# A change to a kernel

A Trainium2 kernel in raw Bass. Each change is traced through the code before it is run; then its result is given, and at the end why.

## The inputs

From the reference program:

~~~python
D_MODEL = 1024
BATCH = 1
SEQ = 256
DEPTH = 1
HEAD_DIM = 64
N_HEADS_FOX = 8
N_HEADS_MOBA = 8
FOX_WIDTH = N_HEADS_FOX * HEAD_DIM
MOBA_WIDTH = N_HEADS_MOBA * HEAD_DIM
MIX_WIDTH = FOX_WIDTH + MOBA_WIDTH
IN_WIDTH = 3 * FOX_WIDTH + 3 * MOBA_WIDTH + N_HEADS_FOX
Q_BLOCK = 128
MOBA_BLOCK = 256
MOBA_TOPK = 3
MOBA_Q_CHUNK = 64
NUM_BUCKETS = 32
MAX_DISTANCE = 128
N_EXPERTS = 32
TOP_K = 4
D_EXPERT = D_MODEL
SWIGLU_LIMIT = 7.0
SWIGLU_ALPHA = 1.702
EXPERT_ROW_BLOCK = 128
RMS_EPS = 1e-6
D_FF = 2816
F_GROUPS = 4
F_GROUP_CH = 128
F_WIDTH = F_GROUPS * F_GROUP_CH
DA_HEADS = 4
DA_HEAD_DIM = 64
DA_V_DIM = 2 * DA_HEAD_DIM
QK_WIDTH = DA_HEADS * 2 * DA_HEAD_DIM
V_WIDTH = DA_HEADS * DA_V_DIM
GATE_WIDTH = 2 * D_MODEL
IN_WIDTH_2 = F_WIDTH + 2 * QK_WIDTH + V_WIDTH + GATE_WIDTH
REL_BUCKETS = 32
REL_MAX_DIST = 128
NORM_EPS = 1e-6
SUBLN_EPS = 1e-5
_drawn_inputs = setup_inputs
def setup_inputs(seed=0):
    out = dict(first_inputs(seed))
    for name, value in second_inputs(seed + 1).items():
        if name != "x":
            out[name + "_2"] = value
    return out
def setup_inputs(seed=0):
    import zlib
    import numpy as np
    out = dict(_drawn_inputs(seed))
    spreads = {}
    factors = {'g_post_ffn': 3.39,
     'b_router': 2.841,
     'b_gate_up': 8.0,
     'b_down': 8.0,
     'ffn1_norm_2': 6.884,
     'mix_norm_2': 4.402,
     'lambda_q2_2': 37.52,
     'lambda_k2_2': 200.0,
     'subln_g_2': 179.325,
     'ffn2_norm_2': 29.562,
     'final_norm_2': 22.516,
     'rel_bias_2': 7.101,
     'lambda_k1_2': 4.118}
    for name, (base, spread) in spreads.items():
        noise = np.random.default_rng([zlib.crc32(name.encode()), seed]).standard_normal(out[name].shape)
        drawn = base * np.exp(spread * noise) if base else spread * noise
        out[name] = jnp.asarray(drawn.astype(out[name].dtype))
    for name, factor in factors.items():
        out[name] = (out[name] * factor).astype(out[name].dtype)
    return out
~~~

## The kernel

This version passes the check below. Parts that the changes do not touch are left out, as marked.

~~~python
import math
from contextlib import ExitStack
import concourse.bass as bass
import numpy as np
from concourse import mybir
F32 = mybir.dt.float32
F32R = mybir.dt.float32r
I32 = mybir.dt.int32
U32 = mybir.dt.uint32
ALU = mybir.AluOpType
ACT = mybir.ActivationFunctionType
AX = mybir.AxisListType.X
P = 128
T = 256
TT = T // P
D = 1024
KT = D // P
HALF = 512
DH = 64
NHEAD = 16
NE = 32
TOPK = 4
CH = 32
NCH = T // CH
QUARTERS = P // CH
QC = D // QUARTERS
GR = P
NGR = T // GR
# ... lines 29 to 46 left out
    for tt in range(TT):
# ... lines 48 to 60 left out
def two_blocks(nc, a, const1, const2, out):
    with ExitStack() as ctx:
        def sb(name, cols, parts=P, dt=F32):
            return ctx.enter_context(nc.sbuf_tensor(name, [parts, cols], dt))
# ... lines 65 to 69 left out
        def sem(name):
            if name not in sems:
                sems[name] = ctx.enter_context(nc.semaphore(name))
            return sems[name]
        PS = ctx.enter_context(nc.psum_tensor("PS", [P, 8, HALF], F32))
# ... lines 75 to 77 left out
        XNf = sb("XN", TT * D)
        xn_at = last_address(TT * D)
        XN = XNf[:, :].rearrange("p (t d) -> p t d", t=TT)
# ... lines 81 to 87 stand in the diff
        IOTA = sb("iota", P)
        ONES = sb("ones", P)
        VALS = sb("vals", 32 * 4)
        VC = sb("veccols", 104)
        AB = sb("adacols", 32)
        ST = sb("stats", 96)
        COND = sb("cond", 8)
        CNT = ctx.enter_context(nc.sbuf_tensor("counts", [1, NE + 2], I32))
        toeplitz_dram = nc.dram_tensor("toeplitz_rows", (8, 384), F32, kind="Internal").ap()
        def area(off, *shape, parts=P):
            n = int(np.prod(shape))
            assert off + n <= ARENA_COLS
            v = arena[0:parts, off:off + n]
            if len(shape) == 2:
                v = v.rearrange("p (a b) -> p a b", a=shape[0])
            elif len(shape) == 3:
                v = v.rearrange("p (a b c) -> p a b c", a=shape[0], b=shape[1])
            return v
        ident = K1[:, :]
        ones = ONES[:, :]
        BIAS2 = area(0, 4, TT, T)
        GGF = area(2048, D)
        GGM = area(3072, D)
# ... lines 111 to 114 left out
        V = [area(8192, TT, HALF), area(9216, TT, HALF)]
# ... lines 116 to 124 left out
        MR = [area(10240, D, parts=1), HTf[0:1, 0:D]]
        GB = HTf[:, D:D + 2 * QC].rearrange("p (a b) -> p a b", a=2)
        OH = area(4096, T, parts=NE)
        RB1 = area(4352, 8, parts=NE)
        VROWS = area(4480, P, parts=R_END)
# ... lines 130 to 144 stand in the diff
        ESEL = [area(12288 + CH * j, CH) for j in range(2)]
        WR = area(5120, KT, NE)
        BRR = area(5376, NE, parts=1)
        BDN = area(4096, D, parts=NE)
        GTT = area(5440, T, parts=NE)
        LG = area(5696, TT, NE)
        MK = area(5760, TT, NE)
        RT = area(5824, TT, 64)
# ... lines 153 to 158 left out
        GS = area(4096, KT, T)
# ... lines 160 to 170 left out
        QT2, KT2, V2 = area(8192, 4, T), area(9216, 4, T), area(10240, TT, HALF)
# ... lines 172 to 174 left out
        U2 = XNf[:, 0:1024].rearrange("p (t n) -> p t n", t=TT)
        GF = [XNf[:, 1024:1536], XNf[:, 1536:2048]]
        PD = [area(11264, 2, T), area(11776, 2, T), area(3072, 2, T)]
        PT2 = area(12288, TT, T)
        ON = XNf[:, 0:1024].rearrange("p (t h v) -> p t h v", t=TT, h=4)
        OT = XNf[:, 1024:2048].rearrange("p (h t) -> p h t", h=4)
# ... lines 181 to 183 left out
        ADA, WIN, WOUT, MOE0 = [0, 1, 5, 6, 7, 8], [2, 3, 4], 9, 10
# ... lines 185 to 189 left out
        turn = 0
# ... lines 191 to 203 left out
        def slab_view(g):
            s = slot_of[g]
            return ring[:, s * SLAB:(s + 1) * SLAB].rearrange("p (k n) -> p k n", k=KT)
# ... lines 207 to 231 left out
        def piece_views(p):
            slab, kind, k0, n0 = pieces[p]
# ... lines 234 to 238 left out
        def unit(kind, slab, n0, eng, op, dst, tt=0, gate_tile=None, gate=0, guard=0):
# ... lines 240 to 269 left out
        def ffn_units(base):
            used = [0] * KT
            for j in range(3):
                n = min(KT, FT - j * KT)
                gates = [unit("T", base + 2 * j, t * P, "A", "silu", GS[:, t, :], guard=used[t]) for t in range(n)]
# ... lines 275 to 302 left out
        expert_mm = [sem("gate_mm"), sem("up_mm"), sem("expert_down_mm")]
        slot_full = [sem(f"slot{s}_full") for s in range(SLOTS)]
        def done(e, c=NCH - 1):
            return NCH * e + c + 2
        def before(e, c=0):
            return NCH * e + c + 1
        def g_done(e, g=NGR - 1):
            return NGR * e + g + 2
        def g_before(e, g=0):
            return NGR * e + g + 1
        def slab_wait(eng, g):
            eng.wait_ge(slot_full[slot_of[g]], full_count[g])
        def moe_slab_wait(eng, i, j):
            g = MOE0 + j
            eng.wait_ge(slot_full[g % SLOTS], i * 48 + full_count[g])
        def steps(eng, count, body, counted, n, size, value):
            body(0)
            def level(c):
                if c == n:
                    return
                with eng.If(count > size * c):
                    body(c)
# ... lines 325 to 330 left out
        def chunks(eng, count, e, body, counted):
            steps(eng, count, body, counted, NCH, CH, lambda c: done(e, c))
        def load_count(eng, e):
            return eng.value_load(CNT[0:1, bass.ds(e, 1)], min_val=0, max_val=T)
        def groups(eng, count, e, body, counted):
# ... lines 336 to 351 stand in the diff
                if g == MOE0 + 1:
                    sp.wait_ge(sem("piece_mm"), PIECES0)
                elif g == WOUT2:
                    sp.wait_ge(sem("piece_mm"), down_done[0])
                elif prev is not None:
                    if MOE0 <= prev < FF1:
                        m = prev - MOE0
                        sp.wait_ge(expert_mm[m % 3], done(m // 3))
                    else:
                        sp.wait_ge(*release[prev])
                m = g - MOE0
                src = expert_source(m, m // 3) if MOE0 <= g < FF1 else sources[g]
                dst = slab_view(g)[:, 0:src.shape[1], 0:src.shape[2]]
# ... lines 365 to 367 left out
            with nc.allow_non_contiguous_dma(reason="a few small vectors"):
# ... lines 369 to 382 left out
                small(BDN, a["b_down"][0], "bdn_in")
                small(BGU[0:NE], a["b_gate_up"][0], "bgu_in")
                pos = a["positions_2"]
                small(POS_RAW[:, 0:T], bass.AP(tensor=pos.tensor, offset=pos.offset, ap=[[0, P], [1, T]]), "pos_in")
                small(POS_RAW[:, T:NP], pos.rearrange("o (t p) -> p (o t)", p=P), "pos_in")
            load(WOUT + SLOTS)
            with sp.Fori(0, NE // 4 - 1) as i:
                for j in range(12):
                    sp.wait_ge(expert_mm[j % 3], i * (4 * NCH) + done(j // 3))
# ... lines 392 to 394 left out
                    sp.dma_start(slab_view(g), expert_source(m, e)).then_inc(slot_full[g % SLOTS], 16)
# ... lines 396 to 403 left out
            for tt in range(TT):
                sp.wait_ge(sem("result_ready"), tt + 1)
                sp.dma_start(out[0, tt * P:(tt + 1) * P, :], XN[:, tt, :]).then_inc(sem("stored"), 16)
# ... lines 407 to 461 left out
        def _(act):
# ... lines 463 to 466 left out
            def f(out_, in_, func=ACT.Copy, **kw):
                return nc.scalar.activation(out_, in_, func, **kw)
# ... lines 469 to 501 left out
            def norm(k, scale, bias):
                for tt in range(TT):
# ... lines 504 to 507 left out
                    f(XN[:, tt, :], X[:, tt, :], ACT.Square, accum_out=ST[:, tt:tt + 1]).then_inc(sem("norm_ssq"), 1)
                    act.wait_ge(sem("norm_ms"), TT * k + tt + 1)
                    f(ST[:, 4 + tt:5 + tt], ST[:, 2 + tt:3 + tt], ACT.Sqrt).then_inc(sem("norm_root"), 1)
# ... lines 511 to 530 left out
                if k == 0:
                    for half in range(2):
                        act.wait_ge(sem("ht_A"), 2 * half + 2)
                        act.wait_ge(sem("ht_D"), 2 * half + 2)
# ... lines 535 to 543 stand in the diff
            act.wait_ge(sem("veccols"), 1)
            f(COND[:, :], VC[:, 0:8], ACT.Sigmoid).then_inc(sem("cond_sig"), 1)
            norm(0, AB[:, 8:16], AB[:, 0:8])
# ... lines 547 to 551 left out
            for t in range(NHEAD + 2):
                if t < NHEAD:
# ... lines 554 to 559 left out
                    f(PR[b][:, 0:P], PS[:, bank, 0:P], ACT.Exp, bias=ST[:, 16 + 2 * b:17 + 2 * b],
                      accum_out=ST[:, 22 + 2 * b:23 + 2 * b])
                    f(PR[b][:, P:3 * P], PS[:, bank, P:3 * P], ACT.Exp, bias=ST[:, 17 + 2 * b:18 + 2 * b],
                      accum_out=ST[:, 23 + 2 * b:24 + 2 * b]).then_inc(sem("att_exp"), 1)
# ... lines 564 to 573 left out
            for tt in range(TT):
                act.wait_ge(sem("router_max"), tt + 1)
                f(RT[:, tt, 16:20], RT[:, tt, 0:4], ACT.Exp, bias=RT[:, tt, 24:25],
                  accum_out=RT[:, tt, 25:26]).then_inc(sem("router_exp"), 1)
# ... lines 578 to 623 stand in the diff
            split_until(down_done[0] + 2)
            load_root()
            norm(3, VC[:, R_MN:R_MN + 8], None)
            copy_units(m2[0], m3[0])
            act.wait_ge(sem("lam_dots"), 1)
            f(ST[0:1, 76:78], ST[0:1, 74:76], ACT.Exp).then_inc(sem("lam_exp"), 1)
# ... lines 630 to 632 left out
            for t in range(8 + 2):
# ... lines 634 to 639 left out
                if t < 8:
# ... lines 641 to 647 left out
                    for c in range(2):
                        ins = f(PD[b][:, c, :], PS[:, b, c * T:(c + 1) * T], ACT.Exp,
                                bias=ST[:, 16 + 2 * b + c:17 + 2 * b + c],
                                accum_out=ST[:, 22 + 2 * b + c:23 + 2 * b + c])
# ... lines 652 to 654 left out
            for s in range(8):
                f(area(11264 + s * P, P), PS[:, 4 + s // 4, (s % 4) * P:(s % 4 + 1) * P], ACT.Square,
                  accum_out=ST[:, 40 + s:41 + s]).then_inc(sem("sub_ssq"), 1)
            act.wait_ge(sem("sub_ms"), 1)
            f(ST[:, 56:64], ST[:, 48:56], ACT.Sqrt).then_inc(sem("sub_root"), 1)
            act.wait_ge(sem("sub_turned"), 2)
            f(OT[:, 2:4, :], PS[:, 1, :].rearrange("p (h t) -> p h t", h=2), scale=ST[:, 73:74]).then_inc(sem("sub_sb"), 1)
# ... lines 662 to 667 left out
        def _(pe):
            mm = nc.tensor.matmul
# ... lines 670 to 713 left out
            def by_token(lhs, g, s):
                w = slab_view(g)
                for tt in range(TT):
                    for h in range(2):
                        for k in range(KT):
                            ins = mm(PS[:, 4 + 2 * tt + h, :], lhs[:, k, tt * P:(tt + 1) * P],
                                     w[:, k, h * HALF:(h + 1) * HALF], start=k == 0, stop=k == KT - 1,
                                     skip_group_check=True)
# ... lines 722 to 734 left out
            def ada_cols(part):
# ... lines 736 to 740 left out
                row = MR[part > 1]
# ... lines 742 to 754 left out
            nc.tensor.transpose(PS[:, 7, 0:R_END], VROWS, ident[0:R_END, 0:R_END]).then_inc(sem("vec_mm"), 1)
            pe.wait_ge(sem("oh_in"), 32)
            mm(PS[0:8, 5, 0:T], RB1, OH, start=True, stop=True).then_inc(sem("trow_mm"), 1)
            pe.wait_ge(sem("cond"), 1)
            pe.wait_ge(sem("ones"), 1)
# ... lines 760 to 787 left out
            for t in range(NHEAD + 3):
# ... lines 789 to 807 left out
                if t >= 3:
# ... lines 809 to 815 left out
                    mm(y[:, P:T], V[kind][:, 0, col:col + DH], pt[:, P:2 * P], start=True, stop=False)
                    mm(y[:, P:T], V[kind][:, 1, col:col + DH], pt[:, 2 * P:3 * P], start=False,
                       stop=True).then_inc(sem("att_mixed"), 1)
                if 2 <= t < NHEAD + 2:
# ... lines 820 to 823 left out
                    for n in range(3):
                        ins = nc.tensor.transpose(PS[:, 2 + h % 2, n * P:(n + 1) * P], PR[h % 3][:, n * P:(n + 1) * P], ident)
# ... lines 826 to 832 left out
            for tt in range(TT):
                for k in range(KT):
                    mm(PS[:, 4, tt * NE:(tt + 1) * NE], HT[:, k, tt * P:(tt + 1) * P], WR[:, k, :], start=k == 0, stop=False)
                ins = mm(PS[:, 4, tt * NE:(tt + 1) * NE], ones[0:1, :], BRR, start=False, stop=True)
            ins.then_inc(sem("router_mm"), 1)
            for tt in range(TT):
                for h in range(2):
                    for k in range(4):
                        ins = nc.tensor.transpose(PS[:, 2 * tt + h, k * P:(k + 1) * P], HT[:, 4 * h + k, tt * P:(tt + 1) * P], ident)
                    ins.then_inc(sem("htok_mm"), 1)
            pe.wait_ge(sem("chosen"), 1)
            mm(PS[:, 5, 0:NE], TRI[:, 0, 0:P], MK[:, 0, :], start=True, stop=True)
            mm(PS[:, 5, NE:2 * NE], TRI[:, 0, P:T], MK[:, 0, :], start=True, stop=False)
            mm(PS[:, 5, NE:2 * NE], TRI[:, 1, P:T], MK[:, 1, :], start=False, stop=True)
            mm(PS[0:1, 5, 2 * NE:3 * NE], ones[:, 0:1], MK[:, 0, :], start=True, stop=False)
            mm(PS[0:1, 5, 2 * NE:3 * NE], ones[:, 0:1], MK[:, 1, :], start=False, stop=True).then_inc(sem("rank_mm"), 1)
            for tt in range(TT):
                ins = nc.tensor.transpose(PS[0:NE, 6, tt * P:(tt + 1) * P], GT[:, tt, 0:NE], ident)
            ins.then_inc(sem("gates_mm"), 1)
            pe.wait_ge(sem("gates_sb"), 1)
# ... lines 853 to 875 stand in the diff
                if bias is not None:
                    col0, selector = bias
                    for t in range(QUARTERS):
                        mm(PS[CH * t:CH * (t + 1), bank, 0:QC], selector, BGU[:, col0 + t * QC:col0 + (t + 1) * QC],
                           start=True, stop=False)
                for k in range(KT):
                    for t in range(QUARTERS):
# ... lines 883 to 961 stand in the diff
                    for n, p in enumerate(slab_pieces):
                        kt0, h = KT * j + n // 2 * 2, n % 2
                        tok_piece(p, (HH, HL), kt0, lambda tt: 4 + 2 * tt + h, kt0 == 0, kt0 == FT - 2)
# ... lines 965 to 972 left out
            for g in range(5):
                if g < 4:
                    if g >= 2:
                        pe.wait_ge(sem("four_pos_sb"), g - 1)
                    for st in range(TT):
                        ins = mm(PS[:, 4 + g % 2, :], U2[:, st, g * P:(g + 1) * P], CS[:, st, :], start=st == 0, stop=st == 1)
                    ins.then_inc(sem("four_pos_mm"), 1)
                if g >= 1:
# ... lines 981 to 984 left out
                    for c in range(2):
                        ins = mm(PS[:, 6 + h % 2, 0:T], CC[:, c, :], GF[h % 2][:, c * T:(c + 1) * T], start=c == 0, stop=c == 1)
# ... lines 987 to 989 left out
            mm(PS[:, 7, 0:1], ones[0:1, :], ST[0:1, 79:80], start=True, stop=True).then_inc(sem("lam_mm"), 1)
            def scores(t, c):
                h, qt, bank = t // 2, t % 2, PS[:, t % 3, c * T:(c + 1) * T]
                mm(bank, QT2[DH * c:DH * c + DH, h, qt * P:(qt + 1) * P], KT2[DH * c:DH * c + DH, h, :],
                   start=True, stop=False)
                return mm(bank, ident, BIAS2[:, h, qt, :], start=False, stop=True)
# ... lines 996 to 1046 left out
        def _(dve):
# ... lines 1048 to 1053 left out
            def stt(out_, in0, scalar, in1, op0, op1):
                return v.scalar_tensor_tensor(out=out_, in0=in0, scalar=scalar, in1=in1, op0=op0, op1=op1)
# ... lines 1056 to 1096 left out
            def row_scale(k, tt):
                n = TT * k + tt + 1
                dve.wait_ge(sem("norm_ssq"), n)
                v.tensor_scalar(ST[:, 2 + tt:3 + tt], ST[:, tt:tt + 1], 1.0 / D, 1e-6, ALU.mult, ALU.add).then_inc(sem("norm_ms"), 1)
                dve.wait_ge(sem("norm_root"), n)
                link(v.reciprocal(ST[:, 6 + tt:7 + tt], ST[:, 4 + tt:5 + tt]))
            def norm(k, scale, bias, add=None):
                for tt in range(TT):
                    if add is not None:
                        add(tt)
                    row_scale(k, tt)
                    v.tensor_scalar(XN[:, tt, :], X[:, tt, :], ST[:, 6 + tt:7 + tt], None, ALU.mult).then_inc(sem("xn"), 1)
# ... lines 1109 to 1114 left out
                if k >= 2:
                    if k != 3:
                        split_until(split[0] + 1)
                    for kt in range(KT):
                        dve.wait_ge(sem("ht_high"), KT * (k - 2) + (kt | 1) + 1)
                        stt(HTL[:, kt, :], PS[:, kt // 2, (kt % 2) * T:(kt % 2 + 1) * T], scale[:, kt:kt + 1],
                            HTH[:, kt, :], ALU.mult, ALU.subtract).then_inc(sem("ht_low"), 1)
                    return
                for kt in (0, 1, 4, 5):
# ... lines 1124 to 1127 left out
                    else:
                        ins = v.tensor_scalar(HT[:, kt, :], src, scale[:, kt:kt + 1], bias[:, kt:kt + 1], ALU.mult, ALU.add)
# ... lines 1130 to 1132 left out
                        dve.wait_ge(sem("ht1_high"), half + 1)
                        ks = slice(half * KT // 2, (half + 1) * KT // 2)
                        v.tensor_tensor(HTL[:, ks, :], HT[:, ks, :], HTH1[:, ks, :], ALU.subtract).then_inc(sem("ht1_low"), 1)
# ... lines 1136 to 1149 stand in the diff
                def add(tt):
                    if tt == 0 and n is not None:
                        dve.wait_ge(sem("first_rows_mm"), n)
                    else:
                        dve.wait_ge(sem(whole), count)
                    for h in range(2):
                        xs = X[:, tt, h * HALF:(h + 1) * HALF]
                        ins = stt(xs, PS[:, 4 + 2 * tt + h, :], weight, xs, ALU.mult, ALU.add)
                    ins.then_inc(sem("x_ver"), 1)
                return add
            def ada_row(part, gb):
                dve.wait_ge(sem("ada_rows_mm"), part + 1)
                for t in range(QUARTERS):
                    r = MR[part > 1][:, t * QC:(t + 1) * QC]
                    src = PS[CH * t:CH * t + 1, 6, 0:QC]
                    if gb is None:
                        ins = v.tensor_copy(r, src)
                    else:
                        dve.wait_ge(sem("gb_in"), gb)
                        b, g = (GB[CH * t:CH * t + 1, n, :] for n in range(2))
                        link(v.tensor_tensor(b, src, b, ALU.add))
                        ins = v.tensor_tensor(r, b, g, ALU.mult)
                ins.then_inc(sem("ada_row"), 1)
            def ada_cols(part):
# ... lines 1174 to 1177 left out
                ins = v.tensor_tensor(dst, PS[:, 7, 0:8], bias, ALU.add)
                if part in (1, 4):
                    link(ins)
                    g = VC[:, R_GPM:R_GPM + 8] if part == 1 else VC[:, R_GPF:R_GPF + 8]
                    ins = stt(dst, dst, 1.0, g, ALU.add, ALU.mult)
                ins.then_inc(sem("ada_cols"), 1)
            def gg_half(part, h):
                dve.wait_ge(sem("spread_mm"), 1 + h + (2 if part == 5 else 0))
                gg = GGM if part == 2 else GGF
                v.tensor_copy(gg[:, h * HALF:(h + 1) * HALF], PS[:, 7, :]).then_inc(sem("gg_half"), 1)
            v.memset(ones, 1.0).then_inc(sem("ones"), 1)
# ... lines 1189 to 1202 left out
            stt(FEX[:, 0, :], PS[:, 7, 0:16], 0.0, FEX[:, 1, :], ALU.max, ALU.subtract).then_inc(sem("forget_abs"), 1)
            dve.wait_ge(sem("forget_exp"), 1)
            v.tensor_scalar(FEX[:, 2, :], FEX[:, 2, :], 1.0, None, ALU.add).then_inc(sem("forget_one"), 1)
# ... lines 1206 to 1242 left out
            for tt in range(TT):
# ... lines 1244 to 1251 left out
                for k in range(TOPK):
                    ix, g = r[:, 8 + k:9 + k], r[:, 20 + k:21 + k]
                    if k == 0:
                        v.tensor_scalar(MK[:, tt, :], IOTA[:, 0:NE], ix, None, ALU.is_equal)
                        link(v.tensor_scalar(GT[:, tt, 0:NE], IOTA[:, 0:NE], ix, g, ALU.is_equal, ALU.mult))
                    else:
                        link(stt(MK[:, tt, :], IOTA[:, 0:NE], ix, MK[:, tt, :], ALU.is_equal, ALU.add))
                        link(v.tensor_scalar(r[:, 32:64], IOTA[:, 0:NE], ix, g, ALU.is_equal, ALU.mult))
                        link(v.tensor_tensor(GT[:, tt, 0:NE], GT[:, tt, 0:NE], r[:, 32:64], ALU.add))
            v.memset(GT[:, :, NE:NE + 1], 0.0)
            v.memset(CNT[0:1, NE:NE + 2], 0)
            v.memset(POS, -1000.0).then_inc(sem("chosen"), 1)
            for h in range(2):
                dve.wait_ge(sem("htok_mm"), 1 + h)
                v.tensor_copy(XN[:, 0, h * HALF:(h + 1) * HALF], PS[:, h, :]).then_inc(sem("htok_D"), 1)
# ... lines 1267 to 1269 left out
            link(stt(POS[:, 0, :, 0:NE], rank, 999.0, MK, ALU.add, ALU.mult))
            link(v.tensor_scalar(POS[:, 0, :, 0:NE], POS[:, 0, :, 0:NE], -1000.0, None, ALU.add))
            for g in range(1, NGR):
                v.tensor_scalar(POS[:, g, :, 0:NE], POS[:, 0, :, 0:NE], -float(GR * g), None, ALU.add)
            v.tensor_copy(CNT[0:1, 0:NE], PS[0:1, 5, 2 * NE:3 * NE]).then_inc(sem("routed"), 1)
            dve.wait_ge(sem("gates_mm"), 1)
            v.tensor_copy(GTT, PS[0:NE, 6, 0:T]).then_inc(sem("gates_sb"), 1)
            dve.wait_ge(sem("pos_in"), 32)
            v.tensor_scalar(POS_HI, POS_RAW, 16, None, ALU.arith_shift_right)
# ... lines 1279 to 1285 stand in the diff
                def body(g):
                    for tt in range(TT):
                        ins = v.tensor_scalar(SEL[g][:, tt, :], IOTA[:, 0:GR], POS[:, g, tt, bass.ds(e, 1)], None,
# ... lines 1289 to 1305 stand in the diff
                        dve.wait_ge(sem("gated"), before(e, c))
                        v.tensor_scalar(GC, PS[:, c % 2, 0:QC], 7.0, None, ALU.min).then_inc(sem("gate_min"), 1)
                        dve.wait_ge(sem("sig"), done(e, c))
# ... lines 1309 to 1342 stand in the diff
                                    ALU.is_equal).then_inc(sem("bias2"), 1)
                    dve.wait_ge(sem("bias2"), e * 2 + 2)
                    for h in range(4):
                        acc = BIAS2[:, h, :, :].rearrange("p a b -> p (a b)")
                        ins = stt(acc, BKM, VALS[:, bass.ds(e * 4 + h, 1)], acc, ALU.mult, ALU.add)
                    ins.then_inc(sem("bias2"), 1)
# ... lines 1349 to 1355 left out
            for j in range(2):
                link(v.tensor_tensor(LAMR[:, 2 * j, :], LAMR[:, 2 * j, :], LAMR[:, 2 * j + 1, :], ALU.mult))
                ins = v.tensor_reduce(ST[0:1, 74 + j:75 + j], LAMR[:, 2 * j, :], AX, ALU.add)
            ins.then_inc(sem("lam_dots"), 1)
            dve.wait_ge(sem("lam_exp"), 1)
            link(v.tensor_tensor(ST[0:1, 78:79], ST[0:1, 76:77], ST[0:1, 77:78], ALU.subtract))
            v.tensor_scalar(ST[0:1, 79:80], ST[0:1, 78:79], -1.0, -LAMBDA_INIT, ALU.mult, ALU.add).then_inc(sem("lam_row"), 1)
# ... lines 1363 to 1368 left out
            link(v.tensor_copy(ST[:, 72:73], PS[:, 7, 0:1]))
            for t in range(8 + 1):
                if t < 8:
                    b = t % 3
                    m = ST[:, 16 + 2 * b:18 + 2 * b]
# ... lines 1374 to 1376 left out
                if t >= 1:
# ... lines 1378 to 1380 left out
                    link(v.reciprocal(r, ST[:, 22 + 2 * (s % 3):24 + 2 * (s % 3)]))
                    link(v.tensor_scalar(pr[:, 1, :], pr[:, 1, :], r[:, 1:2], ST[:, 72:73], ALU.mult, ALU.mult))
                    stt(pr[:, 0, :], pr[:, 0, :], r[:, 0:1], pr[:, 1, :], ALU.mult, ALU.add).then_inc(sem("diff_norm"), 1)
            dve.wait_ge(sem("sub_ssq"), 8)
            v.tensor_scalar(ST[:, 48:56], ST[:, 40:48], 1.0 / P, 1e-5, ALU.mult, ALU.add).then_inc(sem("sub_ms"), 1)
            dve.wait_ge(sem("sub_root"), 1)
            link(v.reciprocal(ST[:, 64:72], ST[:, 56:64]))
            for qt in range(TT):
                for h in range(4):
                    ins = v.tensor_scalar(ON[:, qt, h, :], PS[:, 4 + qt, h * P:(h + 1) * P],
                                          ST[:, 64 + 4 * qt + h:65 + 4 * qt + h], None, ALU.mult)
                ins.then_inc(sem("sub_norm"), 1)
            dve.wait_ge(sem("sub_turned"), 1)
            v.tensor_scalar(OT[:, 0:2, :], PS[:, 0, :].rearrange("p (h t) -> p h t", h=2), ST[:, 73:74], None,
                            ALU.mult).then_inc(sem("sub_sb_D"), 1)
            for j in range(KT):
# ... lines 1397 to 1400 left out
                v.tensor_tensor(MT[:, j, :], MG[:, 0:T], MG[:, T:2 * T], ALU.add).then_inc(sem("merged"), 1)
# ... lines 1402 to 1404 left out
            add = add_result(0.5, None, "piece_mm", down_done[1])
            for tt in range(TT):
                add(tt)
# ... lines 1408 to 1410 left out
                stt(XN[:, tt, :], X[:, tt, :], ST[:, 6 + tt:7 + tt], FNR, ALU.mult, ALU.mult).then_inc(sem("result_ready"), 1)
NAMES = ["x", "c", "w_ada", "b_ada", "g_pre_mix", "g_post_mix", "w_in", "b_forget", "rel_bias", "w_out", "g_pre_ffn",
         "g_post_ffn", "w_router", "b_router", "w_gate_up", "b_gate_up", "w_down", "b_down", "positions_2",
         "rel_bias_2", "ffn1_norm_2", "ffn1_wg_2", "ffn1_wu_2", "ffn1_wd_2", "mix_norm_2", "w_in_2", "lambda_q1_2",
         "lambda_k1_2", "lambda_q2_2", "lambda_k2_2", "subln_g_2", "w_fourier_out_2", "w_attn_out_2", "w_out_2",
         "ffn2_norm_2", "ffn2_wg_2", "ffn2_wu_2", "ffn2_wd_2", "final_norm_2"]
# ... lines 1417 to 1423 stand in the diff
           for n, x in arrays.items()}
    out = nc.dram_tensor("out", (1, T, D), F32, kind="ExternalOutput").ap()
    two_blocks(nc, aps, aps["tables"], aps["fourier_tables"], out)
    r = run_bass_kernel_spmd(nc, [{"in_" + n: x for n, x in arrays.items()}], core_ids=[0])
    return r.results[0]["out"]
~~~

## The check

Each version is built for the chip and then run in the instruction-level simulator with its race detector on. The run must end, and the outputs must be finite and agree with the reference within bounds. A version can fail by a data race, a semaphore race, a deadlock, NaN or inf, wrong values, a read of memory that it has not written, or a refusal by the build. The simulator fills memory that was never written with NaN and refuses most reads of bytes that still belong to an earlier tile. The race detector takes semaphore waits and drains, with what follows from them, as order. Queue order serves between TensorE's matmuls and transposes, except in the row-tile case below; on another engine it does not order a compute instruction's write after an earlier compute instruction's read, whatever the distance. It also counts as data races, when nothing orders them, two engines on one PSUM bank and 32-partition quadrant, reads included; two matmuls from different row tiles of one tiling mode into one bank and quadrant; and two Pool instructions in which different Q7 cores both read or both write the same 16 partitions, the cores being counted from each operand's start partition. A wait on an engine's compute instruction covers its earlier compute instructions. Most reads of SBUF or PSUM bytes last written under another tensor's name are refused, padding included.

## Change 1, to the kernel above

~~~diff
--- before.py
+++ after.py
@@ -81,7 +81,7 @@
         HTf = sb("HT", KT * T)
         ht_at = last_address(KT * T)
         HT = HTf[:, :].rearrange("p (k t) -> p k t", k=KT)
-        ARENA_COLS = 13270
+        ARENA_COLS = 16512
         arena = sb("arena", ARENA_COLS)
         arena_at = last_address(ARENA_COLS)
         K1 = sb("ident", P)
@@ -130,15 +130,14 @@
         BK = area(12752, TT, T)
         FEX = area(10240, 3, 16)
         MIXT = XNf[:, :].rearrange("p (k t) -> p k t", k=KT)
-        YS = area(3072, NGR, D)
-        GA = [area(5120 + QC * c, QC) for c in range(NCH)]
-        HIDT = [area(5120 + QC * c, 2, P) for c in range(NCH)]
+        GA = [area(3072 + QC * c, QC) for c in range(NCH)]
+        HID = [area(5120 + QC * c, KT, CH) for c in range(NCH)]
+        SG = [area(13272 + QC * c, TT, P) for c in range(NCH)]
+        SGT = [area(13272 + QC * c, T) for c in range(NCH)]
         BGU = area(7168, 2 * D)
-        XTE = [HTf[:, 1024 * g:1024 * (g + 1)].rearrange("p (k j) -> p k j", k=KT) for g in range(NGR)]
+        XTE = [HTf[:, QC * c:QC * (c + 1)].rearrange("p (k j) -> p k j", k=KT) for c in range(NCH)]
         SEL = [area(9216 + 256 * g, TT, GR) for g in range(NGR)]
         GC, SIG, UC = (area(9728 + QC * j, QC) for j in range(3))
-        SG = [area(10496 + 256 * g, TT, GR) for g in range(NGR)]
-        SGT = [area(11008 + 256 * g, T) for g in range(NGR)]
         POS = area(11520, NGR, TT, 33)
         GT = area(11652, TT, 33)
         BKM = area(11776, TT * T)
@@ -336,16 +335,27 @@
             steps(eng, count, body, counted, NGR, GR, lambda g: g_done(e, g))
         def last_piece(u):
             return next(n for n in (PIECES0, PIECES1, len(pieces)) if u["pieces"][-1] < n) - 1
-        def result_tile(c, t):
-            r = CH * (c % (GR // CH))
-            return YS[r:r + CH, c // (GR // CH), QC * t:QC * (t + 1)]
+        def turned(chunk):
+            return chunk.rearrange("p (i k) -> p k i", k=KT)
+        def spot(c):
+            o = CH * (c % (GR // CH))
+            return IOTA[:, o:o + CH].rearrange("p (o j) -> p o j", o=1).to_broadcast([P, QUARTERS, CH])
+        def total(tt, t):
+            return PS[:, 4 + t, QC * tt:QC * (tt + 1)]
+        def total_half(k, tt, h):
+            if k == 0:
+                return PS[:, 4 + 2 * tt + h, :]
+            return PS[:, 4 + 2 * h:6 + 2 * h, QC * tt:QC * (tt + 1)]
+        def half_row(k, row, h):
+            r = row[:, h * HALF:(h + 1) * HALF]
+            return r if k == 0 else r.rearrange("p (a b) -> p a b", a=2)
         block = ctx.enter_context(nc.Block())
         @block.sync
         def _(sp):
             def expert_source(m, e):
                 if m % 3 == 2:
-                    return a["w_down"][0, bass.ds(e, 1)].rearrange("o (k p) n -> p (o k) n", p=P)
-                w = a["w_gate_up"][0, bass.ds(e, 1)].rearrange("o (k p) n -> p (o k) n", p=P)
+                    return a["w_down"][0, bass.ds(e, 1)].rearrange("o (p k) n -> p (o k) n", p=P)
+                w = a["w_gate_up"][0, bass.ds(e, 1)].rearrange("o (p k) n -> p (o k) n", p=P)
                 return w[:, :, (m % 3) * D:(m % 3 + 1) * D]
             def load(g):
                 prev = slab_before[g]
@@ -535,9 +545,11 @@
                         ks = slice(half * KT // 2, (half + 1) * KT // 2)
                         f(HTH1[:, ks, :], HT[:, ks, :]).then_inc(sem("ht1_high"), 1)
             def post_norm(k):
-                for b in range(4):
-                    f(XNf[:, b * HALF:(b + 1) * HALF], PS[:, 4 + b, :], ACT.Square,
-                      accum_out=ST[:, 8 + b:9 + b]).then_inc(sem("post_ssq"), 1)
+                for tt in range(TT):
+                    for h in range(2):
+                        b = 2 * tt + h
+                        f(half_row(k, XN[:, tt, :], h), total_half(k, tt, h), ACT.Square,
+                          accum_out=ST[:, 8 + b:9 + b]).then_inc(sem("post_ssq"), 1)
                 for tt in range(TT):
                     act.wait_ge(sem("post_ms"), TT * k + tt + 1)
                     f(ST[:, 14 + tt:15 + tt], ST[:, 12 + tt:13 + tt], ACT.Sqrt).then_inc(sem("post_root"), 1)
@@ -578,46 +590,28 @@
             for h in range(2):
                 act.wait_ge(sem("htok_mm"), 3 + h)
                 f(XN[:, 1, h * HALF:(h + 1) * HALF], PS[:, 2 + h, :]).then_inc(sem("htok_A"), 1)
-            for s in ("sig", "xt_sb", "hidt_sb", "sgt_sb", "y_A"):
+            for s in ("sig", "sgt_sb", "y_A"):
                 act.sem_inc(sem(s), 1)
             act.wait_ge(sem("routed"), 1)
-            def gathered(e):
-                def body(g):
-                    act.wait_ge(sem("xt_mm"), g_done(e, g))
-                    f(XTE[g], PS[:, 0:2, :].rearrange("p b (k j) -> p (b k) j", k=KT // 2)).then_inc(sem("xt_sb"), 1)
-                return body
-            n0 = act.value_load(CNT[0:1, 0:1], min_val=0, max_val=T)
-            groups(act, n0, 0, gathered(0), [sem("xt_sb")])
             with act.Fori(0, NE // 4) as i:
                 for q in range(4):
                     e = i * 4 + q
-                    n = load_count(act, e) if q == 0 else nn
+                    n = load_count(act, e)
                     def gate(c):
                         act.wait_ge(sem("gate_min"), done(e, c))
                         act.wait_ge(sem("gated"), before(e, c))
                         f(SIG, GC, ACT.Sigmoid, scale=1.702).then_inc(sem("sig"), 1)
                     chunks(act, n, e, gate, [sem("sig")])
-                    nn = load_count(act, e + 1)
-                    act.wait_ge(sem("up_mm"), done(e))
-                    groups(act, nn, e + 1, gathered(e + 1), [sem("xt_sb")])
-                    act.wait_ge(sem("combined"), g_before(e))
-                    def selections(g):
-                        act.wait_ge(sem("sgt_mm"), g_done(e, g))
-                        f(SGT[g], PS[:, 3, 0:T]).then_inc(sem("sgt_sb"), 1)
-                    groups(act, n, e, selections, [sem("sgt_sb")])
-                    def turn(c):
-                        act.wait_ge(sem("hidt_mm"), done(e, c))
-                        f(HIDT[c], PS[:, 2 + c % 2, 0:2 * P].rearrange("p (k j) -> p k j", k=2)).then_inc(sem("hidt_sb"), 1)
-                    chunks(act, n, e, turn, [sem("hidt_sb")])
+                    def selections(c):
+                        act.wait_ge(sem("sgt_mm"), done(e, c))
+                        f(SGT[c], PS[:, c % 2, 0:T]).then_inc(sem("sgt_sb"), 1)
+                    chunks(act, n, e, selections, [sem("sgt_sb")])
                     def result(c):
                         act.wait_ge(sem("expert_down_mm"), done(e, c))
-                        for t in (2, 3):
-                            ins = f(result_tile(c, t), PS[CH * t:CH * (t + 1), c % 2, 0:QC])
-                        ins.then_inc(sem("y_A"), 1)
-                    act.wait_ge(sem("y_zero"), 1)
+                        f(GA[c], PS[:, 2 + c % 2, 0:QC]).then_inc(sem("y_A"), 1)
                     chunks(act, n, e, result, [sem("y_A")])
             load_root()
-            act.wait_ge(sem("combined"), g_done(NE - 1))
+            act.wait_ge(sem("combined"), done(NE - 1))
             post_norm(1)
             norm(2, VC[:, R_F1:R_F1 + 8], None)
             copy_units(m1[0], m2[0])
@@ -853,23 +847,24 @@
             pe.wait_ge(sem("routed"), 1)
             pe.wait_ge(sem("bdn_in"), 16)
             for tt in range(TT):
-                for h in range(2):
-                    ins = mm(PS[:, 4 + 2 * tt + h, :], GTT[:, tt * P:(tt + 1) * P], BDN[:, h * HALF:(h + 1) * HALF],
-                             start=True, stop=False, skip_group_check=True)
+                for t in range(QUARTERS):
+                    ins = mm(total(tt, t), GTT[:, tt * P:(tt + 1) * P], BDN[:, t * QC:(t + 1) * QC],
+                             start=tt == 0, stop=False, skip_group_check=True)
             ins.then_inc(sem("bias_out_mm"), 1)
-            for s in ("xt_mm", "gate_mm", "up_mm", "hidt_mm", "sgt_mm", "expert_down_mm", "combined"):
+            for s in ("xt_mm", "gate_mm", "up_mm", "sgt_mm", "expert_down_mm", "combined"):
                 pe.sem_inc(sem(s), 1)
             pe.wait_ge(sem("htok_A"), 2)
             pe.wait_ge(sem("htok_D"), 2)
             def gather(e):
-                def body(g):
-                    pe.wait_ge(sem("sel"), g_done(e, g))
-                    if g:
-                        pe.wait_ge(sem("xt_sb"), g_done(e, g - 1))
-                    for k in range(KT):
-                        for tt in range(TT):
-                            ins = mm(PS[:, k // 4, (k % 4) * GR:(k % 4 + 1) * GR], XN[:, tt, k * P:(k + 1) * P],
-                                     SEL[g][:, tt, :], start=tt == 0, stop=tt == 1)
+                def body(c):
+                    pe.wait_ge(sem("sel"), g_done(e, c // (GR // CH)))
+                    if c >= 2:
+                        pe.wait_ge(sem("xt_sb"), done(e, c - 2))
+                    o = CH * (c % (GR // CH))
+                    for tt in range(TT):
+                        for t in range(QUARTERS):
+                            ins = mm(PS[CH * t:CH * (t + 1), c % 2, 0:QC], SEL[c // (GR // CH)][:, tt, o:o + CH],
+                                     XN[:, tt, t * QC:(t + 1) * QC], start=tt == 0, stop=tt == 1)
                     ins.then_inc(sem("xt_mm"), 1)
                 return body
             def quarters(bank, lhs, w, bias=None):
@@ -883,79 +878,63 @@
                         ins = mm(PS[CH * t:CH * (t + 1), bank, 0:QC], lhs(k), w[:, k, t * QC:(t + 1) * QC],
                                  start=bias is None and k == 0, stop=k == KT - 1)
                 return ins
-            def slots(c):
-                o = CH * (c % (GR // CH))
-                return lambda k: XTE[c // (GR // CH)][:, k, o:o + CH]
             pe.wait_ge(sem("bgu_in"), 16)
             pe.wait_ge(sem("bgu_zero"), 2)
             n0 = pe.value_load(CNT[0:1, 0:1], min_val=0, max_val=T)
-            groups(pe, n0, 0, gather(0), [sem("xt_mm")])
+            chunks(pe, n0, 0, gather(0), [sem("xt_mm")])
             with pe.Fori(0, NE // 4) as i:
                 for q in range(4):
                     e = i * 4 + q
                     n, nn = (load_count(pe, e), load_count(pe, e + 1)) if q == 0 else (nn, n_after)
                     moe_slab_wait(pe, i, 3 * q)
                     pe.wait_ge(sem("esel"), e + 1)
-                    pe.wait_ge(sem("y_D"), before(e))
-                    pe.wait_ge(sem("y_A"), before(e))
-                    pe.wait_ge(sem("xt_sb"), g_done(e))
                     def gate(c):
+                        pe.wait_ge(sem("xt_sb"), done(e, c))
                         if c >= 2:
                             pe.wait_ge(sem("gate_min"), done(e, c - 2))
-                        quarters(c % 2, slots(c), slab_view(MOE0 + 3 * q), (0, ESEL[q % 2])).then_inc(sem("gate_mm"), 1)
+                        quarters(c % 2, lambda k: XTE[c][:, k, :], slab_view(MOE0 + 3 * q),
+                                 (0, ESEL[q % 2])).then_inc(sem("gate_mm"), 1)
+                    pe.wait_ge(sem("xt_sb"), done(e))
                     chunks(pe, n, e, gate, [sem("gate_mm")])
                     moe_slab_wait(pe, i, 3 * q + 1)
-                    pe.wait_ge(sem("hidt_sb"), before(e))
-                    pe.wait_ge(sem("sgt_sb"), g_before(e))
+                    pe.wait_ge(sem("y_A"), before(e))
                     def up(c):
                         if c >= 2:
                             pe.wait_ge(sem("up_clip"), done(e, c - 2))
-                        quarters(2 + c % 2, slots(c), slab_view(MOE0 + 3 * q + 1), (D, ESEL[q % 2])).then_inc(sem("up_mm"), 1)
+                        quarters(2 + c % 2, lambda k: XTE[c][:, k, :], slab_view(MOE0 + 3 * q + 1),
+                                 (D, ESEL[q % 2])).then_inc(sem("up_mm"), 1)
                     chunks(pe, n, e, up, [sem("up_mm")])
                     pe.wait_ge(sem("gate_min"), done(e))
-                    groups(pe, nn, e + 1, gather(e + 1), [sem("xt_mm")])
+                    def selections(c):
+                        pe.wait_ge(sem("sel_gates"), done(e, c))
+                        if c >= 2:
+                            pe.wait_ge(sem("sgt_sb"), done(e, c - 2))
+                        for tt in range(TT):
+                            ins = nc.tensor.transpose(PS[:, c % 2, tt * P:(tt + 1) * P], SG[c][:, tt, :], ident)
+                        ins.then_inc(sem("sgt_mm"), 1)
+                    chunks(pe, n, e, selections, [sem("sgt_mm")])
+                    pe.wait_ge(sem("sgt_sb"), done(e))
+                    chunks(pe, nn, e + 1, gather(e + 1), [sem("xt_mm")])
+                    moe_slab_wait(pe, i, 3 * q + 2)
                     pe.wait_ge(sem("up_clip"), done(e))
-                    def selections(g):
-                        pe.wait_ge(sem("sel_gates"), g_done(e, g))
-                        if g:
-                            pe.wait_ge(sem("sgt_sb"), g_done(e, g - 1))
-                        for tt in range(TT):
-                            ins = nc.tensor.transpose(PS[:, 3, tt * P:(tt + 1) * P], SG[g][:, tt, :], ident)
-                        ins.then_inc(sem("sgt_mm"), 1)
-                    groups(pe, n, e, selections, [sem("sgt_mm")])
-                    def turn(c):
+                    def down(c):
                         pe.wait_ge(sem("hid"), done(e, c))
-                        if c == 1:
-                            pe.wait_ge(sem("sgt_sb"), g_done(e))
                         if c >= 2:
-                            pe.wait_ge(sem("hidt_sb"), done(e, c - 2))
-                        for j in range(2):
-                            ins = nc.tensor.transpose(PS[:, 2 + c % 2, j * P:(j + 1) * P], GA[c][:, j * P:(j + 1) * P], ident)
-                        ins.then_inc(sem("hidt_mm"), 1)
-                    chunks(pe, n, e, turn, [sem("hidt_mm")])
-                    moe_slab_wait(pe, i, 3 * q + 2)
-                    pe.wait_ge(sem("xt_sb"), g_done(e + 1))
-                    def down(c):
-                        pe.wait_ge(sem("hidt_sb"), done(e, c))
-                        if c >= 2:
-                            pe.wait_ge(sem("y_D"), done(e, c - 2))
                             pe.wait_ge(sem("y_A"), done(e, c - 2))
-                        quarters(c % 2, lambda k: HIDT[c][:, k % 2, (k // 2) * CH:(k // 2 + 1) * CH],
+                        quarters(2 + c % 2, lambda k: HID[c][:, k, :],
                                  slab_view(MOE0 + 3 * q + 2)).then_inc(sem("expert_down_mm"), 1)
                     chunks(pe, n, e, down, [sem("expert_down_mm")])
                     if q < 3:
                         n_after = load_count(pe, e + 2)
-                    def combine(g):
-                        last = GR // CH * (g + 1) - 1
-                        pe.wait_ge(sem("sgt_sb"), g_done(e, g))
-                        pe.wait_ge(sem("y_D"), done(e, last))
-                        pe.wait_ge(sem("y_A"), done(e, last))
+                    def combine(c):
+                        pe.wait_ge(sem("sgt_sb"), done(e, c))
+                        pe.wait_ge(sem("y_A"), done(e, c))
                         for tt in range(TT):
-                            for h in range(2):
-                                ins = mm(PS[:, 4 + 2 * tt + h, :], SGT[g][:, tt * P:(tt + 1) * P],
-                                         YS[:, g, h * HALF:(h + 1) * HALF], start=False, stop=False, skip_group_check=True)
+                            for t in range(QUARTERS):
+                                ins = mm(total(tt, t), SGT[c][CH * t:CH * (t + 1), tt * P:(tt + 1) * P],
+                                         GA[c][CH * t:CH * (t + 1), :], start=False, stop=False, skip_group_check=True)
                         ins.then_inc(sem("combined"), 1)
-                    groups(pe, n, e, combine, [sem("combined")])
+                    chunks(pe, n, e, combine, [sem("combined")])
             def down_products(b):
                 for j, slab_pieces in enumerate(down_pieces[b]):
                     pe.wait_ge(sem("hid_low"), FT * b + min(FT, KT * (j + 1)))
@@ -1136,14 +1115,13 @@
             def post_norm(k, gg):
                 for tt in range(TT):
                     m, r = ST[:, 12 + tt:13 + tt], ST[:, 88 + tt:89 + tt]
-                    dve.wait_ge(sem("post_ssq"), 4 * k + 2 * tt + 2)
+                    dve.wait_ge(sem("post_ssq"), 8 if k else 2 * tt + 2)
                     link(v.tensor_tensor(m, ST[:, 8 + 2 * tt:9 + 2 * tt], ST[:, 9 + 2 * tt:10 + 2 * tt], ALU.add))
                     v.tensor_scalar(m, m, 1.0 / D, 1e-6, ALU.mult, ALU.add).then_inc(sem("post_ms"), 1)
                     dve.wait_ge(sem("post_root"), TT * k + tt + 1)
                     link(v.reciprocal(r, ST[:, 14 + tt:15 + tt]))
                     for h in range(2):
-                        ins = stt(XN[:, tt, h * HALF:(h + 1) * HALF], PS[:, 4 + 2 * tt + h, :], r,
-                                  gg[:, h * HALF:(h + 1) * HALF], ALU.mult, ALU.mult)
+                        ins = stt(half_row(k, XN[:, tt, :], h), total_half(k, tt, h), r, half_row(k, gg, h), ALU.mult, ALU.mult)
                     link(ins)
                     v.tensor_tensor(X[:, tt, :], X[:, tt, :], XN[:, tt, :], ALU.add).then_inc(sem("x_ver"), 1)
             def add_result(weight, n, whole, count):
@@ -1279,7 +1257,7 @@
             link(v.tensor_scalar(POS_LO, POS_RAW, 65535, None, ALU.bitwise_and))
             v.tensor_copy(POS_HF, POS_HI)
             v.tensor_copy(POS_LF, POS_LO).then_inc(sem("pos_parts"), 1)
-            for s in ("sel", "gate_min", "gated", "up_clip", "hid", "sel_gates", "y_D", "bias2"):
+            for s in ("sel", "gate_min", "gated", "up_clip", "product", "hid", "sel_gates", "xt_sb", "bias2"):
                 dve.sem_inc(sem(s), 1)
             dve.wait_ge(sem("routed"), 1)
             def select(e):
@@ -1289,17 +1267,34 @@
                                               ALU.is_equal)
                     ins.then_inc(sem("sel"), 1)
                 return body
+            def spread(e):
+                def body(c):
+                    dve.wait_ge(sem("xt_mm"), done(e, c))
+                    v.transpose(XTE[c], turned(PS[:, c % 2, 0:QC])).then_inc(sem("xt_sb"), 1)
+                return body
             n0 = dve.value_load(CNT[0:1, 0:1], min_val=0, max_val=T)
             groups(dve, n0, 0, select(0), [sem("sel")])
             v.tensor_scalar(ESEL[0], ones[:, 0:CH], ident[:, 0:1], None, ALU.mult).then_inc(sem("esel"), 1)
             dve.wait_ge(sem("bias_out_mm"), 1)
-            v.memset(YS, 0.0).then_inc(sem("y_zero"), 1)
-            dve.wait_ge(sem("y_zero"), 1)
+            chunks(dve, n0, 0, spread(0), [sem("xt_sb")])
             with dve.Fori(0, NE // 4) as i:
                 for q in range(4):
                     e = i * 4 + q
                     n = load_count(dve, e) if q == 0 else nn
-                    dve.wait_ge(sem("expert_down_mm"), before(e))
+                    dve.wait_ge(sem("combined"), before(e))
+                    def gates(c):
+                        for tt in range(TT):
+                            ins = v.tensor_scalar(SG[c][:, tt, :].rearrange("p (o j) -> p o j", o=QUARTERS), spot(c),
+                                                  POS[:, c // (GR // CH), tt, bass.ds(e, 1)], GT[:, tt, bass.ds(e, 1)],
+                                                  ALU.is_equal, ALU.mult)
+                        ins.then_inc(sem("sel_gates"), 1)
+                    chunks(dve, n, e, gates, [sem("sel_gates")])
+                    dve.wait_ge(sem("up_mm"), before(e))
+                    v.tensor_scalar(ESEL[(q + 1) % 2], ones[:, 0:CH], ident[:, bass.ds(e + 1, 1)], None,
+                                    ALU.mult).then_inc(sem("esel"), 1)
+                    dve.wait_ge(sem("xt_mm"), done(e))
+                    nn = load_count(dve, e + 1)
+                    groups(dve, nn, e + 1, select(e + 1), [sem("sel")])
                     def gate(c):
                         dve.wait_ge(sem("gate_mm"), done(e, c))
                         dve.wait_ge(sem("sig"), before(e, c))
@@ -1309,34 +1304,18 @@
                         dve.wait_ge(sem("gate_min"), done(e, c))
                         v.tensor_tensor(GA[c], GC, SIG, ALU.mult).then_inc(sem("gated"), 1)
                     chunks(dve, n, e, gate, [sem("gate_min"), sem("gated")])
-                    dve.wait_ge(sem("up_mm"), before(e))
-                    v.tensor_scalar(ESEL[(q + 1) % 2], ones[:, 0:CH], ident[:, bass.ds(e + 1, 1)], None,
-                                    ALU.mult).then_inc(sem("esel"), 1)
-                    dve.wait_ge(sem("xt_mm"), g_done(e))
-                    nn = load_count(dve, e + 1)
-                    groups(dve, nn, e + 1, select(e + 1), [sem("sel")])
-                    def gates(g):
-                        for tt in range(TT):
-                            ins = v.tensor_scalar(SG[g][:, tt, :], IOTA[:, 0:GR], POS[:, g, tt, bass.ds(e, 1)],
-                                                  GT[:, tt, bass.ds(e, 1)], ALU.is_equal, ALU.mult)
-                        ins.then_inc(sem("sel_gates"), 1)
-                    dve.wait_ge(sem("sgt_mm"), g_before(e))
-                    groups(dve, n, e, gates, [sem("sel_gates")])
                     def up(c):
                         dve.wait_ge(sem("up_mm"), done(e, c))
                         dve.wait_ge(sem("hid"), before(e, c))
                         v.tensor_scalar(UC, PS[:, 2 + c % 2, 0:QC], 7.0, -7.0, ALU.min, ALU.max).then_inc(sem("up_clip"), 1)
                         dve.wait_ge(sem("up_clip"), done(e, c))
                         dve.wait_ge(sem("gated"), done(e, c))
-                        stt(GA[c], UC, 1.0, GA[c], ALU.add, ALU.mult).then_inc(sem("hid"), 1)
-                    chunks(dve, n, e, up, [sem("up_clip"), sem("hid")])
-                    dve.wait_ge(sem("combined"), g_before(e))
-                    def result(c):
-                        dve.wait_ge(sem("expert_down_mm"), done(e, c))
-                        for t in (0, 1):
-                            ins = v.tensor_copy(result_tile(c, t), PS[CH * t:CH * (t + 1), c % 2, 0:QC])
-                        ins.then_inc(sem("y_D"), 1)
-                    chunks(dve, n, e, result, [sem("y_D")])
+                        stt(GA[c], UC, 1.0, GA[c], ALU.add, ALU.mult).then_inc(sem("product"), 1)
+                        dve.wait_ge(sem("product"), done(e, c))
+                        v.transpose(HID[c], turned(GA[c])).then_inc(sem("hid"), 1)
+                    chunks(dve, n, e, up, [sem("up_clip"), sem("product"), sem("hid")])
+                    dve.wait_ge(sem("up_mm"), done(e))
+                    chunks(dve, nn, e + 1, spread(e + 1), [sem("xt_sb")])
                     dve.wait_ge(sem("buckets_ready"), 1)
                     dve.wait_ge(sem("bias2"), e * 2 + 1)
                     v.tensor_scalar(BKM, BK.rearrange("p a b -> p (a b)"), IOTA[:, bass.ds(e, 1)], None,
@@ -1417,7 +1396,7 @@
 def kernel(**inputs):
     import concourse.bacc as bacc
     from concourse.bass_utils import run_bass_kernel_spmd
-    nc = bacc.Bacc("TRN2", target_bir_lowering=False, num_devices=1)
+    nc = bacc.Bacc("TRN2", target_bir_lowering=False, num_devices=1, dynamic_dma_scratch_size=4096)
     arrays = {n: np.ascontiguousarray(inputs[n]) for n in NAMES}
     arrays["tables"], arrays["fourier_tables"] = tables()
     aps = {n: nc.dram_tensor("in_" + n, x.shape, mybir.dt.from_np(x.dtype), kind="ExternalInput").ap()
~~~

### Trace

1. Hunks in order.
- ARENA_COLS goes from 13270 to 16512.
- YS, HIDT, the old SG/SGT are dropped. GA moves to 3072..5119, HID is at 5120..7167, SG and SGT share 13272..15319, and XTE becomes eight 256-column chunks of HT.
- Helpers `turned`, `spot`, `total`, `total_half`, `half_row` replace `result_tile`. Expert weights load as `(p k)`.
- ACT: `post_norm` uses the new halves. The gathered, turn and y_zero parts go. `selections` reads bank c%2, `result` reads bank 2+c%2, and the final wait is `done(NE - 1)`.
- PE: bias products go to `total`, the gather is per chunk, the selections move earlier, and down/combine are per chunk, combine with 32-row operands.
- DVE: `post_ssq` waits for 8, the initial increments change, `spread`, early `gates`, `product` and the transpose to HID are new, and y_D is gone.
- Bacc gets `dynamic_dma_scratch_size=4096`.

2. Space. The printed tensors in columns are: HT 2048, XN 2048, arena 16512, ident, iota, ones and vals 128 each, 104, 32, 96, 8 and 34. X as [128, TT, D] is 2048. The `i * 48` per 12 slabs means 3 fills of 16 per slot, so there are 4 slots of 8192 columns, 32768. The sum is 56210 columns, 224840 bytes. The limit is just under 229376 - 4096 = 225280, leaving less than 440 bytes. The old sum was 211872 against about 212,800, so the account is consistent. X and the ring stand in left-out lines. Pool-queue DMAs, which use the smaller scratch, would also be there and are not guessed at.

3. Does DVE's 32×32 transpose give the layout that the weights have? The gather puts slot j, feature 256t+n at partition 32t+j. `turned` reads n = 8i+k as [p, k, i]. Block k of quadrant t then gives partition 32t+i, position j, feature 256t+8i+k = 8p+k. The load `o (p k) n -> p (o k) n` puts row 8p+k at [p, k]. First (p=0,k=0) is row 0, middle (p=37,k=3) is 299, last (127,7) is 1023. HID from GA has the same form and w_down the same load. The operands are fp32 [128, 8, 32] on both sides, PSUM read and SBUF write, which VectorE may do. The Trainium skill gives DVE transpose as 32×32 blocks; it does not state a limit on a stepped source.

4. Do the accumulation flags hold? In the gather, tt=0 starts each of the four quadrants of bank c%2, and tt=1 adds. The skill's PSUM page clears bits per bank × quadrant, so t=1 does not disturb t=0. For the bias, bank 4+t gets tt=0 with start, which clears the whole bank, then tt=1 without start overwrites columns 256..511. Combine adds with the bits set in both halves.

5. Row tiles. Combine uses `SGT[c][CH * t:CH * (t + 1), ...]` and the same rows of GA, so row tile t writes only bank 4+t. Tiles 0..3 never share a bank. But the bias products with GTT (32 rows, row tile 0) wrote banks 5..7 too; does something separate them? DVE waits `bias_out_mm` 1 before `spread(0)`, which raises `xt_sb`, and PE waits `xt_sb` done(0) before the first gate. That is a semaphore order well ahead of combine. Starts at 0/32/64/96 are legal tile positions.

6. SG content. `spot(c)` repeats IOTA[o:o+32] four times with o = 32(c%4), and POS uses group c//4. c=5 gives group 1, o=32, hence slots 160..191. The transpose places slot j at rows 32t+j for each t, matching GA's rows. `total` gets feature 256t+n of the token.

7. Banks 0 and 1 over one expert. Gate c=0,1 follow `xt_sb` done(e), so DVE has read the gather; c>=2 waits `gate_min`. Selections follow `gate_min` done(e), then `sgt_sb` c-2. Gather e+1 follows `sgt_sb` done(e), then `xt_sb` c-2. Banks 2 and 3: up follows `y_A` before(e), down follows `up_clip` done(e), then `y_A` c-2. Each reader is waited for.

8. Buffers between experts.
- GA[c]: written by gate, updated by up, read by the transpose after `product`. ACT overwrites it after `expert_down_mm`, which came after `hid`. PE reads it in combine, and DVE's next write follows `combined` before(e+1) = 8e+9 = done(e,7).
- HID has the same guard.
- SG/SGT share bytes: ACT overwrites SG[c] after `sgt_mm` done(e,c), and DVE rewrites it after `combined`.
- XTE is rewritten after `up_mm` done(e). SEL is rewritten after `xt_mm` done(e).
- UC waits `hid` before, now raised after `product`, which is stronger.
- ESEL for e+1 follows `up_mm` before(e).
These cover DVE write-after-read cases that queue order would not.

9. Start values. `done(0,0)` is 2 and each sem starts at 1: xt_sb and product on DVE, y_A and sgt_sb on ACT, combined on PE. ACT's old xt_sb increment is removed, so no double start. Else increments belong to the left-out part of `steps`; all three up sems are listed as counted.

10. Is there a cycle? DVE at e: gates need combine e-1, which needs y_A and sgt_sb of e-1, both independent of DVE's e. PE selections need `sel_gates`, issued first on DVE. PE gather e+1 at c=2 needs DVE spread(e+1,0), after DVE up(e), whose `up_mm` PE already issued. ACT goes gate, selections, result, in PE's order. Empty expert: body(0) runs on all engines. No cycle appears for e=0, a middle expert, or 31.

11. Last trip: gather(32) uses CNT[32]=0 and POS column 32 = -1000, giving zeros. PE no longer waits for spread(32) at the end, so could its next write to bank 0 race DVE's read? PE's later transposes need `xn`, raised by DVE after spread in order, and a wait covers earlier instructions. ACT's XN write follows `combined` done(31)=257, later than gather(32) on PE.

12. First trip overlaps: GA covers BDN and HID covers GTT, MK, WR and RT. DVE writes them after `bias_out_mm`, which covers PE's reads. HT is rewritten after the same wait. 13272 upward lies above the old arena end, so no earlier view reaches it.

13. `post_norm(1)`: half h of token tile tt is banks 4+2h and 5+2h, so DVE at tt=0 shares banks with ACT at tt=1. The wait for 8 closes it, since 4 came from k=0. For k=0 tt=0 uses banks 4,5 while ACT may read 6,7, which is clean. Shapes [128,2,256] agree on all operands.

14. Weighing. No printed line gives a fault. The riskiest new access is combine's row-tiled accumulation onto bias written from row tile 0, closed by `dve.wait_ge(sem("bias_out_mm"), 1)` with PE's `xt_sb` wait. What remains is the tight space and scratch, the stepped transpose operand at the build, and unseen waits on `combined`. The forecast is a pass.

Verdict before the run: it passes the check (chance of passing: 77 in 100).

### Result

The version passed the check. It also gave the right result on a Trainium2 chip.

## Why change 1 passed

A near version failed with a data race:

~~~text
PsumBankConflict: PSUM bank conflict (core 0): PE WRITE(PS) and the earlier PE WRITE(PS) both use PSUM bank 6, partitions 0-31, and nothing orders them: the earlier instruction is PE instruction #1258 and engine PE is only synchronized with PE instructions through #1255. PSUM collision: two Tensor Engine matmuls from different row tiles (stationary operands at SBUF partitions 64 and 0, tiling mode 32x128) write the same PSUM bank quadrant (partitions 0-127 and 0-127) without ordering. The PE array runs different row tiles of one tiling mode concurrently; on trn2 this is NRT error 1004 (PSUM_COLLISION) at 4 or more fp32 columns per matmul and silently wrong sums at 1-2 columns.
[cut]
~~~

From that version to this one:

~~~diff
--- before.py
+++ after.py
@@ -342,9 +342,9 @@
             return IOTA[:, o:o + CH].rearrange("p (o j) -> p o j", o=1).to_broadcast([P, QUARTERS, CH])
         def total(tt, t):
-            return PS[:, 4 + 2 * tt + t % 2, QC * (t // 2):QC * (t // 2 + 1)]
+            return PS[:, 4 + t, QC * tt:QC * (tt + 1)]
         def total_half(k, tt, h):
             if k == 0:
                 return PS[:, 4 + 2 * tt + h, :]
-            return PS[:, 4 + 2 * tt:6 + 2 * tt, QC * h:QC * (h + 1)]
+            return PS[:, 4 + 2 * h:6 + 2 * h, QC * tt:QC * (tt + 1)]
         def half_row(k, row, h):
             r = row[:, h * HALF:(h + 1) * HALF]
@@ -850,5 +850,5 @@
                 for t in range(QUARTERS):
                     ins = mm(total(tt, t), GTT[:, tt * P:(tt + 1) * P], BDN[:, t * QC:(t + 1) * QC],
-                             start=t < 2, stop=False, skip_group_check=True)
+                             start=tt == 0, stop=False, skip_group_check=True)
             ins.then_inc(sem("bias_out_mm"), 1)
             for s in ("xt_mm", "gate_mm", "up_mm", "sgt_mm", "expert_down_mm", "combined"):
@@ -930,7 +930,6 @@
                         pe.wait_ge(sem("sgt_sb"), done(e, c))
                         pe.wait_ge(sem("y_A"), done(e, c))
-                        for pair in range(2):
+                        for tt in range(TT):
                             for t in range(QUARTERS):
-                                tt = (t // 2 + pair) % 2
                                 ins = mm(total(tt, t), SGT[c][CH * t:CH * (t + 1), tt * P:(tt + 1) * P],
                                          GA[c][CH * t:CH * (t + 1), :], start=False, stop=False, skip_group_check=True)
@@ -1117,5 +1116,5 @@
                 for tt in range(TT):
                     m, r = ST[:, 12 + tt:13 + tt], ST[:, 88 + tt:89 + tt]
-                    dve.wait_ge(sem("post_ssq"), 4 * k + 2 * tt + 2)
+                    dve.wait_ge(sem("post_ssq"), 8 if k else 2 * tt + 2)
                     link(v.tensor_tensor(m, ST[:, 8 + 2 * tt:9 + 2 * tt], ST[:, 9 + 2 * tt:10 + 2 * tt], ALU.add))
                     v.tensor_scalar(m, m, 1.0 / D, 1e-6, ALU.mult, ALU.add).then_inc(sem("post_ms"), 1)
~~~

The easiest place to break was `combine`. It multiplies 32-row operands, `SGT[c][CH * t:CH * (t + 1), ...]` with the same rows of `GA[c]`, so the four values of t are four row tiles that the PE array can run at once. The deciding rule stands in the message, the check's text and the PSUM page: two row tiles of one tiling mode may not write one bank and quadrant unordered. Queue order does not serve there.

Here `PS[:, 4 + t, QC * tt:QC * (tt + 1)]` gives tile t bank 4+t for both values of tt, in every chunk and expert. The bias products also write banks 5 to 7 from row tile 0. They are separated by `dve.wait_ge(sem("bias_out_mm"), 1)`, then `spread(0)` raising `xt_sb`, which PE awaits before its gates.

The near version used bank `4 + 2 * tt + t % 2` with `tt = (t // 2 + pair) % 2`. In pair 0 the tiles 0, 1, 2, 3 write banks 4, 5, 6, 7. Pair 1 opens with tile 0 on bank 6, which tile 2, at partition 64, wrote two matmuls before with no wait between. The message names bank 6, partitions 64 and 0 and mode 32x128, so this is likely the pair, PE #1258 being the earlier one. The same layout would also have put tile 2 on bank 4 after tile 0.

The trace in hindsight. The forecast was right. Step 5 decided it: "Tiles 0..3 never share a bank", plus the `xt_sb` chain behind the bias. The sums recount: 56210 columns, 224840 bytes, less than 440 to spare; `done(31)` is 257. The result settles the tight space of step 2 and the stepped transpose operand of step 3, on the chip too. Step 2 rested on left-out lines for X and the ring, step 9 for the else increments in `steps`, and step 11 for the `xn` wait before PE's later transposes.

To carry over. When matmul operands are cut to 32-row slices, list for each row tile the PSUM banks and quadrants it writes over the whole loop, and require either a bank or quadrant of its own or a wait or an explicit drain between tiles of one tiling mode, earlier matmuls into those banks included.
